# A change to a kernel

A Trainium2 kernel in raw Bass. Each change is traced through the code before it is run; then its result is given, and at the end why.

## The inputs

From the reference program:

~~~python
D_MODEL = 1024
BATCH = 1
SEQ = 1024
DEPTH = 1
CHUNK = 64
Q_BLOCK = 128
MLA_HEADS = 8
QK_NOPE_DIM = 64
QK_ROPE_DIM = 32
QK_HEAD_DIM = QK_NOPE_DIM + QK_ROPE_DIM
V_HEAD_DIM = 64
Q_LORA_RANK = 256
KV_LORA_RANK = 128
ROPE_THETA = 10000.0
CONV_WIDTH = D_MODEL // 2
CONV_KERNEL = 31
N_BRANCHES = 2
N_GROUPS = 4
EXPERTS_PER_GROUP = 8
N_EXPERTS = N_GROUPS * EXPERTS_PER_GROUP
TOP_K_IN_GROUP = 2
EXPERT_FF = 256
EPS = 1e-6
IN_SIZES = (Q_LORA_RANK, KV_LORA_RANK, QK_ROPE_DIM, 2 * CONV_WIDTH, N_BRANCHES * D_MODEL)
IN_COLS = sum(IN_SIZES)
IN_SPLITS = tuple(int(v) for v in np.cumsum(IN_SIZES)[:-1])
kernel_name = "hybrid_mla_conformer_hiermoe_block"
~~~

The reference program's inputs, by name, type and shape:

~~~text
x: float32 [1, 1024, 1024]
positions: int32 [1, 1024]
g_mix: float32 [1, 1024]
w_in: float32 [1, 1024, 3488]
g_q_lora: float32 [1, 256]
w_uq: float32 [1, 256, 768]
g_kv_lora: float32 [1, 128]
w_ukv: float32 [1, 128, 1024]
g_qk_q: float32 [1, 96]
g_qk_k: float32 [1, 96]
w_o_mla: float32 [1, 512, 1024]
w_dw: float32 [1, 31, 512]
b_dw: float32 [1, 512]
g_conv_ln: float32 [1, 512]
b_conv_ln: float32 [1, 512]
w_conv_out: float32 [1, 512, 1024]
b_gates: float32 [1, 2048]
w_out: float32 [1, 1024, 1024]
g_ffn: float32 [1, 1024]
w_group_router: float32 [1, 1024, 4]
b_group_router: float32 [1, 4]
w_expert_router: float32 [1, 1024, 32]
b_expert_router: float32 [1, 32]
w_e_gate: float32 [1, 32, 1024, 256]
w_e_up: float32 [1, 32, 1024, 256]
w_e_down: float32 [1, 32, 256, 1024]
~~~

## The kernel

This version passes the check below. Parts that the changes do not touch are left out, as marked.

~~~python
import concourse.bass as bass
from concourse import mybir
from contextlib import ExitStack
F32 = mybir.dt.float32
F32R = mybir.dt.float32r
BF16 = mybir.dt.bfloat16
I32 = mybir.dt.int32
U32 = mybir.dt.uint32
ALU = mybir.AluOpType
ACT = mybir.ActivationFunctionType
AX = mybir.AxisListType
P = 128
D = 1024
T = 1024
NTILE = T // P
KD = D // P
HEADS, NOPE, ROPE, VD = 8, 64, 32, 64
QK = NOPE + ROPE
HALF = ROPE // 2
QL, KVL = 256, 128
DOWN = QL + KVL + ROPE
CW = 512
NC = CW // P
TAPS = 31
PAD = TAPS - 1
NG, EPG, FF = 4, 8, 256
NE = NG * EPG
EPS = 1e-6
CHUNK = 64
MASKED = -1e30
THETA = 10000.0
MAXB = 2 * T // P + NE
SLOTS = 4
NBT = MAXB + SLOTS
GLU_UNITS = 2 * NC
GATE_UNITS = 2 * D // P
IN_UNITS = GLU_UNITS + GATE_UNITS
OUT_UNITS = D // P
TAPS_PER_UNIT = 7
LN_UNIT = 20
def build(nc, x, positions, g_mix, w_in, g_q_lora, w_uq, g_kv_lora, w_ukv, g_qk_q, g_qk_k,
# ... lines 42 to 44 left out
    K = 1024
    base = (nc.sbuf_base + 127) // 128 * 128
    at = {"top": base}
    def place(name, shape, dt, offset):
        return nc.alloc_sbuf_tensor_at(name, shape, dt, offset=offset)
    def room(nbytes):
        o = at["top"]
        at["top"] += (nbytes + 31) // 32 * 32
        assert at["top"] <= nc.sbuf_usable_end, at["top"]
        return o
    def small(name, shape, dt=F32):
        n = 2 if dt == BF16 else 4
        for s in shape[1:]:
            n *= s
        return place(name, shape, dt, room(n))
    R1 = room(64 * K)
    R2 = room(64 * K)
    R3 = room(32 * K)
    R6 = room(24 * K)
# ... lines 64 to 75 left out
    UW = T + PAD
    up = [place(f"up{c}", [P, UW], F32, o) for c, o in enumerate((R3 + 16 * K, R3 + 20 * K + 256, R2 + 48 * K, R2 + 56 * K))]
    sg = place("sg", [P, T], F32, R3 + 25 * K)
    QTO = room(8 * K)
# ... lines 80 to 98 left out
    x1 = place("x1", [P, NTILE, D], F32, R1)
# ... lines 100 to 104 left out
    WO = (R2, R2 + 24 * K, R1 + 32 * K, R6)
# ... lines 106 to 109 left out
    yb = [place(f"yb{i}", [P, D], F32, R3 + 4 * K * i) for i in range(2)]
    sil = place("sil", [P, FF], F32, R3 + 8 * K)
    mid = place("mid", [P, FF], F32, R3 + 9 * K)
    midT = place("midT", [P, 2, P], F32, R3 + 10 * K)
    yg = [place(f"yg{j}", [P, 2, D], F32, R2 + 8 * K * j) for j in range(NTILE)]
    On = small("On", [P, HEADS * VD])
    QDO = room(NTILE * DOWN * 4)
    qd = place("qd", [P, NTILE, DOWN], F32, QDO)
# ... lines 118 to 122 left out
    before = small("before", [P, P], BF16)
# ... lines 124 to 126 left out
    V_GM, V_BG, V_BD, V_GL, V_BL, V_GQ, V_GK, V_NQ, V_NK = 0, 8, 24, 28, 32, 36, 38, 39, 40
    NV = 41
# ... lines 129 to 158 left out
    s8 = [small(f"s8_{i}", [P, NTILE]) for i in range(6)]
    wt = small("wt", [P, 2, NTILE])
    pre = place("pre", [P, NTILE + 1, NE], F32, R3 + 17 * K)
    nb = small("nb", [P, NE])
    incl = small("incl", [P, NE])
# ... lines 164 to 169 left out
    plo_i = small("plo_i", [P, 2, NTILE], I32)
    phi = small("phi", [P, 2, NTILE])
    plo = small("plo", [P, 2, NTILE])
    yrow = small("yrow", [P, 2, NTILE])
    iop = place("iop", [P, P], F32, R6 + 6 * K)
    iob = place("iob", [P, NBT], F32, R6 + 6 * K + 512)
    ohp = place("ohp", [P, 2 * NTILE, P], F32, R6 + 8 * K)
    ohb = place("ohb", [P, 2 * NTILE, NBT], F32, R6 + 16 * K)
    down4 = small("down4", [P, NG])
    down32 = small("down32", [P, NE])
    io8 = small("io8", [P, 8])
    io4 = small("io4", [1, MAXB // SLOTS])
    cmpb = place("cmpb", [1, NBT, NE], F32, R2 + 32 * K)
    cmp4 = small("cmp4", [1, MAXB // SLOTS])
    bexp_f = small("bexp_f", [1, NBT])
    bexp = small("bexp", [1, NBT], I32)
    ntrip_f = small("ntrip_f", [1, 1])
    ntrip_i = small("ntrip_i", [1, 2], I32)
    one32 = small("one32", [P, NE])
    srow = small("srow", [P, NBT], I32)
    stok = small("stok", [P, NBT], I32)
    icol = [small(f"icol{i}", [P, 1], I32) for i in range(2)]
    rcol = [small(f"rcol{i}", [P, 1], I32) for i in range(2)]
    eps = small("eps", [P, 1])
    mhalf = small("mhalf", [P, 2, HEADS])
    tick_a, tick_d, tick_p = [small(f"tick_{e}", [1, 2]) for e in "adp"]
    h2_d = nc.dram_tensor("h2_rows", (T, D), F32, kind="Internal").ap()
    y_d = nc.dram_tensor("y_rows", (2 * T, D), F32, kind="Internal").ap()
    first_d = nc.dram_tensor("first", (2, P), F32, kind="Internal").ap()
    pb = nc.alloc_psum_tensor("pb", [P, 8, 512], F32)
    def banks(a, n):
        return pb[:, a:a + n, :].rearrange("p b f -> p (b f)")
    ctx = ExitStack()
    with ctx:
        ctx.enter_context(nc.allow_non_contiguous_dma(reason="small per-channel vectors"))
        def sem(name):
            return ctx.enter_context(nc.semaphore(name))
# ... lines 207 to 216 left out
        dch, ach, pch = sem("dve_chain"), sem("act_chain"), sem("pool_chain")
# ... lines 218 to 237 left out
        ohpb_ok, slot_ps, iota_ok = [sem(n) for n in ("slot_factors", "slot_ps", "iota_ok")]
        w_in0 = [sem(f"wgu_in{i}") for i in range(SLOTS)]
        w_in1 = [sem(f"wed_in{i}") for i in range(SLOTS)]
        ic_ok, hg_zero = sem("index_col"), sem("hg_zero")
        hg_in = [sem("hg_in0"), sem("hg_in1")]
        hgt_ps, hgt_ok, gu_ps, sil_ok, mid_ok, mt_ps, mt_ok, y_ps, y_a, y_d_ok = [sem(n) for n in
            ("hgT_ps", "hgT_ok", "gate_up", "silu", "mid", "midT_ps", "midT_ok", "y_ps", "y_sb_a", "y_sb_d")]
        y_out = [sem("y_out0"), sem("y_out1")]
        y_all = sem("y_all")
        wt_ok = sem("token_weights")
        yg_in = [sem(f"yg_in{j}") for j in range(NTILE)]
        ob_ok = sem("ob_ok")
        o_out = sem("o_out")
        x_v = x[0].rearrange("(j p) d -> j p d", p=P)
        out_v = out[0].rearrange("(j p) d -> j p d", p=P)
        win_v = w_in[0].rearrange("(k p) c -> p k c", p=P)
        wo_v = w_o_mla[0].rearrange("(k p) c -> p k c", p=P)
        wco_v = w_conv_out[0].rearrange("(k p) c -> p k c", p=P)
        def unit_col(u):
            if u < GLU_UNITS:
                return DOWN + (CW if u % 2 == 0 else 0) + (u // 2) * P
            return DOWN + 2 * CW + (u - GLU_UNITS) * P
        PREP = ["qdT", "q0", "q1", "kv0", "kv1", "qT0", "qT1", "kT0", "kT1"]
        GU_BANK = (2, 6)
        WOUT_ORDER = (4, 5, 6, 7, 0, 1, 2, 3)
        EARLY = ((NTILE - 1) * HEADS + 4, (NTILE - 1) * HEADS + 5)
        def slots(j, h, part):
            got = [("oT", j - 1)] if (h, part) == (2, 1) and j else []
            nxt = {(0, 0): "qdT", (0, 1): "q0", (1, 0): "q1", (1, 1): "kv0", (2, 0): "kv1",
                   (4, 1): "qT0", (5, 0): "qT1", (5, 1): "kT0", (6, 0): "kT1"}
            return got + ([(nxt[h, part], j + 1)] if j + 1 < NTILE and (h, part) in nxt else [])
# ... lines 269 to 276 left out
        def _(sp):
# ... lines 278 to 325 left out
                if j >= 1:
                    sp.wait_ge(h2_ok, j)
                    sp.dma_start(h2_d[(j - 1) * P:j * P, :], h2[:, (j - 1) % 2, :]).then_inc(h2_out[(j - 1) % 2], 16)
            sp.wait_ge(route_ok, 1)
            ntrip = sp.value_load(ntrip_i[0:1, 0:1], min_val=2, max_val=MAXB // SLOTS)
            def load_expert(b, e, used):
                if used is not None:
                    sp.wait_ge(gu_ps, used)
                sp.dma_start(wgu[b][:, :, 0:FF], w_e_gate[0][bass.ds(e, 1), :, :].rearrange("e (k p) f -> p (e k) f", p=P)).then_inc(w_in0[b], 16)
                sp.dma_start(wgu[b][:, :, FF:2 * FF], w_e_up[0][bass.ds(e, 1), :, :].rearrange("e (k p) f -> p (e k) f", p=P)).then_inc(w_in0[b], 16)
                if used is not None:
                    sp.wait_ge(y_ps, used)
                sp.dma_start(wed[b][:, :, :], w_e_down[0][bass.ds(e, 1), :, :].rearrange("e (k p) f -> p (e k) f", p=P)).then_inc(w_in1[b], 16)
            for q in range(SLOTS):
                if q == 1:
                    sp.wait_ge(hg_in[0], 16)
                if q == 2:
                    for i in range(2):
                        sp.wait_ge(h2_out[i], 16 * NTILE // 2)
                if q == 3:
                    sp.wait_ge(wt_ok, 1)
                load_expert(q, sp.value_load(bexp[0:1, q:q + 1], min_val=0, max_val=NE - 1), None)
            with sp.Fori(0, ntrip - 1) as i:
                for q in range(SLOTS):
                    e = sp.value_load(bexp[0:1, bass.ds(i * SLOTS + (q + SLOTS), 1)], min_val=0, max_val=NE - 1)
                    load_expert(q, e, i * SLOTS + (q + 1))
            sp.wait_ge(y_all, 2)
            y_v = y_d.rearrange("(j p c) d -> j p c d", p=P, c=2)
            for j in range(NTILE):
                sp.dma_start(yg[j][:, :, :], y_v[j]).then_inc(yg_in[j], 16)
            for j in range(NTILE):
                sp.wait_ge(ob_ok, j + 1)
                sp.dma_start(out_v[j], x1[:, j, :]).then_inc(o_out, 16)
            sp.wait_ge(o_out, 16 * NTILE)
        @block.gpsimd
        def _(pool):
            g = nc.gpsimd
            n = [0]
            def link(ins):
                n[0] += 1
                ins.then_inc(pch, 1)
                pool.wait_ge(pch, n[0])
            link(g.memset(ident[:, :], 0.0))
            g.affine_select(out=ident[:, :], in_=ident[:, :], compare_op=ALU.not_equal, fill=1.0, base=0,
                            pattern=[[-1, P]], channel_multiplier=1).then_inc(ident_ok, 1)
            g.memset(mean_w[:, :], 1.0 / CW)
            g.memset(tick_a[:, :], 0.0)
# ... lines 373 to 383 left out
            link(g.memset(mrow[:, :, :], 0.0))
            g.memset(mrow[:, 0, 0:CHUNK], 1.0)
            g.memset(mrow[:, 1, CHUNK:P], MASKED)
            g.iota(yrow[:, :, :], pattern=[[1, 2], [2 * P, NTILE]], base=-2 * T, channel_multiplier=2, allow_small_or_imprecise_dtypes=True)
            g.iota(down4[:, :], pattern=[[-1, NG]], base=NG, channel_multiplier=0, allow_small_or_imprecise_dtypes=True)
            g.iota(down32[:, :], pattern=[[-1, NE]], base=NE, channel_multiplier=0, allow_small_or_imprecise_dtypes=True)
            g.iota(io8[:, :], pattern=[[P, 8]], base=0, channel_multiplier=0, allow_small_or_imprecise_dtypes=True)
            g.iota(io4[:, :], pattern=[[SLOTS, MAXB // SLOTS]], base=0, channel_multiplier=0, allow_small_or_imprecise_dtypes=True).then_inc(consts, 1)
            def rstd(dst, src, count, power):
                link(g.tensor_scalar(dst, src, 1.0 / count, EPS, ALU.mult, ALU.add))
                return g.tensor_tensor(dst, dst, power, ALU.pow)
            for j in range(NTILE):
                pool.wait_ge(s_ss, j + 1)
                rstd(rs1[:, j:j + 1], ss1[:, j:j + 1], D, mhalf[:, 0, 0:1]).then_inc(s_rs, 1)
            pool.wait_ge(ss3_ok, NTILE)
            for c, width in enumerate((QL, KVL)):
                rstd(ss3[:, c, :], ss3[:, c, :], width, mhalf[:, 0, :]).then_inc(down_rs, 1)
            for t in range(NTILE):
                pool.wait_ge(head_ss, 2 * t + 1)
                link(rstd(ssh[:, 0, :], ssh[:, 0, :], QK, mhalf[:, 0, :]))
                link(g.tensor_tensor(qn[:, :, :], qn[:, :, :], ssh[:, 0, :].unsqueeze(2).broadcast_to([P, HEADS, QK]), ALU.mult))
                rot = qn[:, :, NOPE:QK]
                if t == 0:
                    pool.wait_ge(tab_ok, 1)
                g.tensor_tensor(tmpr[:, :, 0:HALF], rot[:, :, HALF:ROPE], rtab[:, 1, t:t + 1, 0:HALF].broadcast_to([P, HEADS, HALF]), ALU.mult)
                link(g.tensor_tensor(tmpr[:, :, HALF:ROPE], rot[:, :, 0:HALF], rtab[:, 1, t:t + 1, HALF:ROPE].broadcast_to([P, HEADS, HALF]), ALU.mult))
                link(g.tensor_tensor(rot, rot, rtab[:, 0, t:t + 1, :].broadcast_to([P, HEADS, ROPE]), ALU.mult))
                g.tensor_tensor(rot, rot, tmpr[:, :, :], ALU.add).then_inc(qk_ok, 1)
                pool.wait_ge(head_ss, 2 * t + 2)
                link(rstd(ssh[:, 1, :], ssh[:, 1, :], QK, mhalf[:, 0, :]))
                g.tensor_tensor(kn[:, :, 0:NOPE], kn[:, :, 0:NOPE], ssh[:, 1, :].unsqueeze(2).broadcast_to([P, HEADS, NOPE]), ALU.mult)
                g.tensor_tensor(kn[:, :, NOPE:QK], krr[:, t:t + 1, :].broadcast_to([P, HEADS, ROPE]),
                                ssh[:, 1, :].unsqueeze(2).broadcast_to([P, HEADS, ROPE]), ALU.mult).then_inc(qk_ok, 1)
            for j in range(NTILE):
                pool.wait_ge(ss7, j + 1)
                rstd(rs1[:, j:j + 1], ss1[:, j:j + 1], D, mhalf[:, 0, 0:1]).then_inc(rs7, 1)
            g.iota(iop[:, :], pattern=[[1, P]], base=0, channel_multiplier=0, allow_small_or_imprecise_dtypes=True)
            g.iota(iob[:, :], pattern=[[1, NBT]], base=0, channel_multiplier=0, allow_small_or_imprecise_dtypes=True).then_inc(iota_ok, 1)
            pool.wait_ge(a_ok, 1)
            for b in range(2):
                g.memset(hg[b][:, :], 0.0).then_inc(hg_zero, 1)
            for b in range(2):
                pool.dma_start(first_d[b:b + 1, :].rearrange("a p -> p a"), ident[:, 0:1]).then_inc(y_out[b], 16)
            for i in range(2):
                pool.wait_ge(h2_out[i], 16 * NTILE // 2)
            pool.wait_ge(route_ok, 1)
            ntrip = pool.value_load(ntrip_i[0:1, 0:1], min_val=2, max_val=MAXB // SLOTS)
            def gather(b, count):
                pool.wait_ge(ic_ok, count)
                pool.sem_inc(pch, 1)
                g.indirect_dma_start(out=hg[b][:, :], out_offset=None, in_=h2_d,
                                     in_offset=bass.IndirectOffsetOnAxis(ap=icol[b][:, 0:1].bitcast(U32), axis=0),
                                     bounds_check=T - 1, oob_is_err=False).then_inc(hg_in[b], 16)
            def scatter(b, count):
                pool.wait_ge(y_a, count + 1)
                pool.sem_inc(pch, 1)
                pool.wait_ge(y_d_ok, count + 1)
                pool.sem_inc(pch, 1)
                g.indirect_dma_start(out=y_d, out_offset=bass.IndirectOffsetOnAxis(ap=rcol[b][:, 0:1].bitcast(U32), axis=0),
                                     in_=yb[b][:, :], in_offset=None,
                                     bounds_check=2 * T - 1, oob_is_err=False).then_inc(y_out[b], 16)
            pool.wait_ge(hg_zero, 2)
            for k in range(SLOTS):
                gather(k % 2, k + 1)
            with pool.Fori(0, ntrip) as i:
                for q in range(SLOTS):
                    gather(q % 2, i * SLOTS + (q + SLOTS + 1))
                    scatter(q % 2, i * SLOTS + (q + 1))
            for b in range(2):
                pool.wait_ge(hg_in[b], ntrip * (8 * SLOTS) + 8 * SLOTS)
                pool.wait_ge(y_out[b], ntrip * (8 * SLOTS) + 16)
                pool.sem_inc(y_all, 1)
        @block.scalar
        def _(act):
# ... lines 458 to 462 left out
            def sumsq(j):
                act.wait_ge(x_in[j], 16)
                if j:
                    act.wait_ge(s_ss, j)
                a.activation(sqj[:, :], xs[:, j, :], ACT.Square, accum_out=ss1[:, j:j + 1]).then_inc(s_ss, 1)
            def down_out(j):
                act.wait_ge(dn_ps, j + 1)
                a.activation(qd[:, j, :], pb[:, 6 + j % 2, 0:DOWN], ACT.Copy).then_inc(dn_ev, 1)
                act.wait_ge(dn_ev, j + 1)
                if j:
                    act.wait_ge(ss3_ok, j)
                for s, (lo, hi) in enumerate(((0, QL), (QL, QL + KVL), (QL + KVL, DOWN))):
                    i = a.activation(sq3[:, lo:hi], qd[:, j, lo:hi], ACT.Square, accum_out=ss3[:, s, j:j + 1])
                i.then_inc(ss3_ok, 1)
# ... lines 477 to 489 left out
            def unit_hi(u):
                act.wait_ge(ws_in[u % 2], 16 * (u // 2 + 1) if u < IN_UNITS else 16 * (IN_UNITS // 2) + 32 * ((u - IN_UNITS) // 2 + 1))
                if u >= 2:
                    act.wait_ge(u_mm, u - 1)
                a.activation(ws[0][:, u % 2, :, :], ws_raw[:, u % 2, :, :], ACT.Copy).then_inc(u_hi, 1)
# ... lines 495 to 528 left out
            def misc(kind, t):
                s = at_stage[kind, t]
                M = pb[:, 7, :]
# ... lines 532 to 557 left out
            def exps(n):
                j, h = divmod(n, HEADS)
                w = (j + 1) * P
                act.wait_ge(mx_ok, n + 1)
                if n >= 2:
                    act.wait_ge(pt_ok, n - 1)
                a.activation(pr[:, n % 2, 0:w], banks(2 * (n % 2), 2)[:, 0:w], ACT.Exp,
                             bias=nmax[:, n % 2:n % 2 + 1], accum_out=rsum[:, j % 2, h:h + 1]).then_inc(ex_ok, 1)
# ... lines 566 to 589 left out
            def wout_half(k):
                if k in (0, 2):
                    act.wait_ge(u_mm, IN_UNITS + OUT_UNITS - 1 + k // 2)
                a.activation(wout_hi[k][:, :], wout[:, k, :], ACT.Copy).then_inc(wo_hi_ok, 1)
# ... lines 594 to 607 left out
            def half_two(j):
                act.wait_ge(h2t_ps, j + 1)
                if j >= 2:
                    act.wait_ge(lg_ps, j - 1)
                a.activation(h2T[:, j % 2, :, :], banks(4, 2).rearrange("p (k t) -> p k t", k=KD), ACT.Copy).then_inc(h2t_ok, 1)
            for j in range(NTILE):
                act.wait_ge(x1_ok, j + 1)
                if j:
                    act.wait_ge(ss7, j)
                a.activation(sq7[:, :], x1[:, j, :], ACT.Square, accum_out=ss1[:, j:j + 1]).then_inc(ss7, 1)
                if j >= 1:
                    half_two(j - 1)
            half_two(NTILE - 1)
            for k in range(2):
# ... lines 622 to 624 left out
                else:
                    a.activation(s8[3][:, :], s8[3][:, :], ACT.Exp).then_inc(r_exp, 1)
            act.wait_ge(route_ok, 1)
            ntrip = act.value_load(ntrip_i[0:1, 0:1], min_val=2, max_val=MAXB // SLOTS)
            with act.Fori(0, ntrip) as i:
                for q in range(SLOTS):
                    nth = i * SLOTS + (q + 1)
                    act.wait_ge(gu_ps, nth)
                    a.activation(sil[:, :], pb[:, GU_BANK[q % 2], 0:FF], ACT.Silu).then_inc(sil_ok, 1)
                    act.wait_ge(y_ps, nth)
                    act.wait_ge(y_out[q % 2], i * (8 * SLOTS) + 16 * (q // 2 + 1))
                    a.activation(yb[q % 2][:, 0:512], pb[:, 4, :], ACT.Copy).then_inc(y_a, 1)
        @block.vector
        def _(dve):
            v = nc.vector
            n = [0]
            def link(ins):
                n[0] += 1
                ins.then_inc(dch, 1)
                dve.wait_ge(dch, n[0])
            def diagonal(j):
                dve.wait_ge(s_rs, j + 1)
                v.tensor_scalar(diag[:, j % 2, :], ident[:, :], rs1[:, j:j + 1], None, ALU.mult).then_inc(s_xn, 1)
            dve.wait_ge(ident_ok, 1)
            diagonal(0)
# ... lines 650 to 659 left out
            def lo_half(j):
                dve.wait_ge(s_hi, j + 1)
                v.tensor_tensor(hT[1][:, :, j * P:(j + 1) * P], hp[:, j % 2, :, :],
                                hT[0][:, :, j * P:(j + 1) * P].bitcast(F32), ALU.subtract).then_inc(s_lo, 1)
# ... lines 664 to 677 left out
            def unit_lo(u):
                dve.wait_ge(u_hi, u + 1)
                if u >= 2:
                    dve.wait_ge(u_mm, u - 1)
                v.tensor_tensor(ws[1][:, u % 2, :, :], ws_raw[:, u % 2, :, :], ws[0][:, u % 2, :, :].bitcast(F32), ALU.subtract).then_inc(u_lo, 1)
            def tap(k):
                c, t = divmod(k, TAPS)
                w = dwc[:, t * NC + c:t * NC + c + 1]
                src = up[c][:, t:t + T]
                if t == 0:
                    link(v.tensor_scalar(cv[:, c, :], src, w, vcol[:, V_BD + c:V_BD + c + 1], ALU.mult, ALU.add))
                else:
                    i = v.scalar_tensor_tensor(out=cv[:, c, :], in0=src, scalar=w, in1=cv[:, c, :], op0=ALU.mult, op1=ALU.add)
                    if t < TAPS - 1:
                        link(i)
                    else:
                        i.then_inc(conv_done, 1)
            def rotary_angles():
# ... lines 696 to 699 left out
                TWO_PI = 6.283185307179586
# ... lines 701 to 708 left out
                PI = 3.1415925
# ... lines 710 to 717 left out
                def gain(w, half):
                    return gqk[:, w, NOPE + half * HALF:NOPE + (half + 1) * HALF].unsqueeze(1).broadcast_to([P, NTILE, HALF])
# ... lines 720 to 767 left out
            def misc(kind, t):
                s = at_stage[kind, t]
                M = pb[:, 7, :]
# ... lines 771 to 786 left out
            def rowmax(n):
                j, h = divmod(n, HEADS)
                dve.wait_ge(sc_ok, n + 1)
                if n >= 2:
                    dve.wait_ge(ex_ok, n - 1)
                v.tensor_reduce(out=nmax[:, n % 2:n % 2 + 1], in_=banks(2 * (n % 2), 2)[:, 0:(j + 1) * P],
                                axis=AX.X, op=ALU.max, negate=True).then_inc(mx_ok, 1)
# ... lines 794 to 825 left out
            def wout_rest(k, count):
                dve.wait_ge(wo_hi_ok, count)
                v.tensor_tensor(wout_lo[:, k, :], wout[:, k, :], wout_hi[k][:, :].bitcast(F32), ALU.subtract).then_inc(wo_lo_ok, 1)
            def merged_lo(c):
                dve.wait_ge(mg_hi_ok, c + 1)
                v.tensor_tensor(mg[1][:, c, :], gates[:, c, :], mg[0][:, c, :].bitcast(F32), ALU.subtract).then_inc(mg_lo_ok, 1)
# ... lines 832 to 847 left out
            def logits_out(j):
                dve.wait_ge(lg_ps, j + 1)
                v.tensor_copy(lg[:, j, :], pb[:, 6, 0:NG])
                v.tensor_copy(le[:, j, :], pb[:, 6, NG:NG + NE]).then_inc(lg_ok, 1)
# ... lines 852 to 867 left out
            def bc(t, n):
                return t.unsqueeze(2).broadcast_to([P, NTILE, n])
            def row(t, n):
                return t.unsqueeze(1).broadcast_to([P, NTILE, n])
# ... lines 872 to 880 left out
            for c in range(2):
# ... lines 882 to 887 left out
                if c == 0:
                    link(v.scalar_tensor_tensor(out=le[:, :, :], in0=oh[0][:, :, :], scalar=2 * MASKED, in1=le[:, :, :], op0=ALU.mult, op1=ALU.add))
            v.tensor_tensor(ab[:, :, :], oh[0][:, :, :], oh[1][:, :, :], ALU.add).then_inc(a_ok, 1)
            v.tensor_tensor(s8[3][:, :], s8[2][:, :], s8[1][:, :], ALU.subtract).then_inc(r_in, 1)
            dve.wait_ge(rc_ps, 1)
            v.memset(pre[:, 0, :], 0.0)
# ... lines 894 to 897 left out
            link(v.reduce_sum(nb[:, :], cmp8[:, :, :], axis=AX.X))
            link(v.tensor_tensor_scan(incl[:, :], one32[:, :], nb[:, :], 0.0, ALU.mult, ALU.add))
            dve.wait_ge(iota_ok, 1)
            link(v.tensor_tensor(cmpb[:, :, :], incl[0:1, :].unsqueeze(1).broadcast_to([1, NBT, NE]), iob[0:1, :].unsqueeze(2).broadcast_to([1, NBT, NE]), ALU.is_le))
            v.tensor_scalar(cmp4[:, :], io4[:, :], incl[0:1, NE - 1:NE], None, ALU.is_lt)
            link(v.reduce_sum(bexp_f[:, :], cmpb[:, :, :], axis=AX.X))
            v.tensor_scalar(bexp[:, :], bexp_f[:, :], float(NE - 1), None, ALU.min)
            link(v.reduce_sum(ntrip_f[:, :], cmp4[:, :], axis=AX.X))
            v.tensor_copy(ntrip_i[:, 0:1], ntrip_f[:, :])
            v.tensor_scalar(ntrip_i[:, 1:2], ntrip_f[:, :], 1.0, None, ALU.subtract).then_inc(route_ok, 1)
            v.tensor_tensor(rank[:, :, :], pb[:, 0, 0:NE * NTILE].rearrange("p (j e) -> p j e", j=NTILE), pre[:, 0:NTILE, :], ALU.add)
            link(v.tensor_tensor(b128[:, :], incl[:, :], nb[:, :], ALU.subtract))
# ... lines 910 to 919 left out
            link(v.tensor_copy(plo[:, :, :], plo_i[:, :, :]))
            def flat(t):
                return t.rearrange("p c j -> p (c j)").unsqueeze(2)
            def count(t, n):
                return t.unsqueeze(1).broadcast_to([P, 2 * NTILE, n])
            link(v.tensor_tensor(ohb[:, :, :], flat(phi[:, :, :]).broadcast_to([P, 2 * NTILE, NBT]), count(iob[:, :], NBT), ALU.is_equal))
            v.tensor_tensor(ohb[:, :, :], ohb[:, :, :], flat(yrow[:, :, :]).broadcast_to([P, 2 * NTILE, NBT]), ALU.mult)
            v.tensor_tensor(ohp[:, :, :], flat(plo[:, :, :]).broadcast_to([P, 2 * NTILE, P]), count(iop[:, :], P), ALU.is_equal).then_inc(ohpb_ok, 1)
            dve.wait_ge(slot_ps, 1)
            link(v.tensor_scalar(srow[:, :], pb[:, 6, 0:NBT], float(2 * T), None, ALU.add))
            link(v.tensor_single_scalar(stok[:, :], srow[:, :], 1, op=ALU.logical_shift_right))
            for b in range(2):
                v.tensor_scalar(icol[b][:, :], stok[:, b:b + 1], 0.0, None, ALU.add).then_inc(ic_ok, 1)
            dve.wait_ge(r_exp, 1)
            link(v.reduce_sum(s8[4][:, :], tg[:, :, :], axis=AX.X))
            dve.wait_ge(r_exp, 2)
            link(v.tensor_scalar(s8[5][:, :], s8[3][:, :], 1.0, None, ALU.add))
            link(v.tensor_tensor(s8[4][:, :], s8[4][:, :], s8[5][:, :], ALU.mult))
            link(v.reciprocal(wt[:, 0, :], s8[4][:, :]))
            v.tensor_tensor(wt[:, 1, :], wt[:, 0, :], s8[3][:, :], ALU.mult).then_inc(wt_ok, 1)
            ntrip = dve.value_load(ntrip_i[0:1, 0:1], min_val=2, max_val=MAXB // SLOTS)
            def gathered_T(b, count, col):
                dve.wait_ge(hgt_ps, count)
                v.tensor_copy(hgT[b][:, :, :], banks(0, 2).rearrange("p (k t) -> p k t", k=KD)).then_inc(hgt_ok, 1)
                v.tensor_scalar(icol[b][:, :], stok[:, bass.ds(col, 1)], 0.0, None, ALU.add).then_inc(ic_ok, 1)
            for k in range(2):
                gathered_T(k, k + 1, k + 2)
            with dve.Fori(0, ntrip) as i:
                for q in range(SLOTS):
                    b, nth = q % 2, i * SLOTS + (q + 1)
                    dve.wait_ge(sil_ok, nth)
                    v.tensor_tensor(mid[:, :], sil[:, :], pb[:, GU_BANK[b], FF:2 * FF], ALU.mult).then_inc(mid_ok, 1)
                    dve.wait_ge(mt_ps, nth)
                    v.tensor_copy(midT[:, :, :], pb[:, 3, 0:FF].rearrange("p (f t) -> p f t", f=2)).then_inc(mt_ok, 1)
                    gathered_T(b, i * SLOTS + (q + 3), i * SLOTS + (q + SLOTS))
                    dve.wait_ge(y_ps, nth)
                    dve.wait_ge(y_out[b], i * (8 * SLOTS) + 16 * (q // 2 + 1))
                    v.tensor_scalar(rcol[b][:, :], srow[:, bass.ds(i * SLOTS + q, 1)], 0.0, None, ALU.add)
                    v.tensor_copy(yb[b][:, 512:1024], pb[:, 5, :]).then_inc(y_d_ok, 1)
            dve.wait_ge(wt_ok, 1)
            for j in range(NTILE):
                dve.wait_ge(yg_in[j], 16)
                link(v.scalar_tensor_tensor(out=x1[:, j, :], in0=yg[j][:, 0, :], scalar=wt[:, 0, j:j + 1], in1=x1[:, j, :], op0=ALU.mult, op1=ALU.add))
                v.scalar_tensor_tensor(out=x1[:, j, :], in0=yg[j][:, 1, :], scalar=wt[:, 1, j:j + 1], in1=x1[:, j, :], op0=ALU.mult, op1=ALU.add).then_inc(ob_ok, 1)
        @block.tensor
        def _(pe):
            t_ = nc.tensor
            def three(out, w, m, start, stop):
                t_.matmul(out, w(0), m(0), start=start, stop=False)
                t_.matmul(out, w(0), m(1), start=False, stop=False)
                return t_.matmul(out, w(1), m(0), start=False, stop=stop)
# ... lines 971 to 975 left out
            t_.transpose(pb[:, 6, 64:64 + TAPS * NC], dwr[:, :], ident[0:TAPS * NC, 0:TAPS * NC])
            t_.transpose(pb[:, 6, 256:256 + NTILE], posf[:, :], ident[0:NTILE, 0:NTILE]).then_inc(vec_t, 1)
            def scaled_T(j):
                pe.wait_ge(s_xn, j + 1)
                pe.wait_ge(x_in[j], 16)
                if j >= 2:
                    pe.wait_ge(s_hp, j - 1)
                for k in range(KD):
                    i = t_.matmul(banks(2 * (j % 2), 2)[:, k * P:(k + 1) * P], xs[:, j, k * P:(k + 1) * P], diag[:, j % 2, :], start=True, stop=True)
                i.then_inc(s_xt, 1)
# ... lines 986 to 1019 left out
            def misc(kind, t):
                s = at_stage[kind, t]
                M = pb[:, 7, :]
# ... lines 1023 to 1047 left out
            def scores(n):
                j, h = divmod(n, HEADS)
                w = (j + 1) * P
                if h == 0:
                    pe.wait_ge(m_free, at_stage["kT1", j] + 1)
                if n >= 2:
                    pe.wait_ge(ex_ok, n - 1)
                S = banks(2 * (n % 2), 2)
                for f in range(0, w, 512):
                    e = min(w, f + 512)
                    t_.matmul(S[:, f:e], qT[0:QK, j % 2, h * P:(h + 1) * P], kT[0:QK, h, f:e], start=True, stop=(e < w))
                t_.matmul(S[:, w - P:w], mrow[0:1, 0, :], mrow[0:1, 1, :], start=False, stop=True).then_inc(sc_ok, 1)
            def probs_T(n):
                j, h = divmod(n, HEADS)
                pe.wait_ge(ex_ok, n + 1)
                if n >= 1:
                    pe.wait_ge(pt_d, n)
                    if (n - 1) // HEADS >= 4:
                        pe.wait_ge(pt_a, n - 4 * HEADS)
                for k in range(j + 1):
                    i = t_.transpose(banks(4, 2)[:, k * P:(k + 1) * P], pr[:, n % 2, k * P:(k + 1) * P], ident[:, :])
                i.then_inc(pt_ok, 1)
            def pv(n):
                j, h = divmod(n, HEADS)
                pe.wait_ge(pt_d, n + 1)
                if j >= 4:
                    pe.wait_ge(pt_a, n + 1 - 4 * HEADS)
                if h == 0 and j:
                    pe.wait_ge(on_ok, j)
                for k in range(j + 1):
                    i = t_.matmul(pb[:, 6, h * VD:(h + 1) * VD], pT[:, n % 2, k * P:(k + 1) * P], vv[:, k, h * VD:(h + 1) * VD], start=(k == 0), stop=(k == j))
                i.then_inc(pv_ok, 1)
# ... lines 1080 to 1113 left out
            def h2_T(j):
                pe.wait_ge(h2_ok, j + 1)
                if j >= 1:
                    pe.wait_ge(h2t_ok, j)
                for k in range(KD):
                    i = t_.transpose(banks(4, 2)[:, k * P:(k + 1) * P], h2[:, j % 2, k * P:(k + 1) * P], ident[:, :])
                i.then_inc(h2t_ps, 1)
            def logits(j):
                pe.wait_ge(h2t_ok, j + 1)
                if j >= 1:
                    pe.wait_ge(lg_ok, j)
                for k in range(KD):
                    t_.matmul(pb[:, 6, 0:NG + NE], h2T[:, j % 2, k, :], wr[:, k, :], start=(k == 0), stop=False)
                t_.matmul(pb[:, 6, 0:NG + NE], one_row[0:1, :], br[0:1, :], start=False, stop=True).then_inc(lg_ps, 1)
            for j in range(NTILE):
                if j >= 2:
# ... lines 1130 to 1146 left out
            A = ab[:, :, :].rearrange("p j e -> p (j e)")
            t_.matmul(pb[:, 0, 0:NE * NTILE], before[:, :], A, start=True, stop=True)
            t_.matmul(pb[:, 0, NE * NTILE:2 * NE * NTILE], ones_b[:, :], A, start=True, stop=True).then_inc(rc_ps, 1)
            pe.wait_ge(ohpb_ok, 1)
            for m in range(2 * NTILE):
                i = t_.matmul(pb[:, 6, 0:NBT], ohp[:, m, :], ohb[:, m, :], start=(m == 0), stop=(m == 2 * NTILE - 1))
            i.then_inc(slot_ps, 1)
            pe.wait_ge(route_ok, 1)
            pe.sem_inc(y_a, 1)
            pe.sem_inc(y_d_ok, 1)
            last = pe.value_load(ntrip_i[0:1, 1:2], min_val=1, max_val=MAXB // SLOTS - 1)
            def gather_T(b, gathers):
                pe.wait_ge(hg_in[b], gathers)
                for k in range(KD):
                    i = t_.transpose(banks(0, 2)[:, k * P:(k + 1) * P], hg[b][:, k * P:(k + 1) * P], ident[:, :])
                i.then_inc(hgt_ps, 1)
            def gate_up(q, i, hgts):
                pe.wait_ge(w_in0[q], i * 32 + 32)
                pe.wait_ge(hgt_ok, hgts)
                for k in range(KD):
                    m = t_.matmul(pb[:, GU_BANK[q % 2], :], hgT[q % 2][:, k, :], wgu[q][:, k, :], start=(k == 0), stop=(k == KD - 1))
                m.then_inc(gu_ps, 1)
            def finish(q, i):
                nth = i * SLOTS + (q + 1)
                pe.wait_ge(mid_ok, nth)
                for f in range(2):
                    m = t_.transpose(pb[:, 3, f * P:(f + 1) * P], mid[:, f * P:(f + 1) * P], ident[:, :])
                m.then_inc(mt_ps, 1)
                gather_T(q % 2, i * (8 * SLOTS) + 16 * (q // 2 + 2))
                pe.wait_ge(mt_ok, nth)
                pe.wait_ge(w_in1[q], i * 16 + 16)
                pe.wait_ge(y_a, nth)
                pe.wait_ge(y_d_ok, nth)
                for h in range(2):
# ... lines 1181 to 1196 left out
_INS = ["x", "positions", "g_mix", "w_in", "g_q_lora", "w_uq", "g_kv_lora", "w_ukv", "g_qk_q", "g_qk_k",
# ... lines 1198 to 1200 left out
_OUTS = [((1, T, D), "float32")]
def kernel(**inputs):
# ... lines 1203 to 1207 left out
    for name in _INS:
        a = np.ascontiguousarray(inputs[name])
        arrays[f"in_{name}"] = a
        args.append(nc.dram_tensor(f"in_{name}", a.shape, mybir.dt.from_np(a.dtype), kind="ExternalInput").ap())
    for i, (shape, dtype) in enumerate(_OUTS):
        args.append(nc.dram_tensor(f"out_{i}", shape, mybir.dt.from_np(np.dtype(dtype)), kind="ExternalOutput").ap())
# ... lines 1214 to 1217 left out
~~~

## The check

Each version is built for the chip and then run in the instruction-level simulator with its race detector on. The run must end, and the outputs must be finite and agree with the reference within bounds. A version can fail by a data race, a semaphore race, a deadlock, NaN or inf, wrong values, a read of memory that it has not written, or a refusal by the build. The simulator fills memory that was never written with NaN and refuses most reads of bytes that still belong to an earlier tile. The race detector takes semaphore waits and drains, with what follows from them, as order. Queue order serves between TensorE's matmuls and transposes, except in the row-tile case below; on another engine it does not order a compute instruction's write after an earlier compute instruction's read, whatever the distance. It also counts as data races, when nothing orders them, two engines on one PSUM bank and 32-partition quadrant, reads included; two matmuls from different row tiles of one tiling mode into one bank and quadrant; and two Pool instructions in which different Q7 cores both read or both write the same 16 partitions, the cores being counted from each operand's start partition. A wait on an engine's compute instruction covers its earlier compute instructions. Most reads of SBUF or PSUM bytes last written under another tensor's name are refused, padding included.

## Change 1, to the kernel above

~~~diff
--- before.py
+++ after.py
@@ -111,7 +111,6 @@
     sil = place("sil", [P, FF], F32, R3 + 8 * K)
     mid = place("mid", [P, FF], F32, R3 + 9 * K)
     midT = place("midT", [P, 2, P], F32, R3 + 10 * K)
-    yg = [place(f"yg{j}", [P, 2, D], F32, R2 + 8 * K * j) for j in range(NTILE)]
     On = small("On", [P, HEADS * VD])
     QDO = room(NTILE * DOWN * 4)
     qd = place("qd", [P, NTILE, DOWN], F32, QDO)
@@ -170,31 +169,32 @@
     plo_i = small("plo_i", [P, 2, NTILE], I32)
     phi = small("phi", [P, 2, NTILE])
     plo = small("plo", [P, 2, NTILE])
-    yrow = small("yrow", [P, 2, NTILE])
+    trow = small("trow", [P, NTILE])
     iop = place("iop", [P, P], F32, R6 + 6 * K)
     iob = place("iob", [P, NBT], F32, R6 + 6 * K + 512)
-    ohp = place("ohp", [P, 2 * NTILE, P], F32, R6 + 8 * K)
+    ohp = place("ohp", [P, 2 * NTILE, P], F32R, R6 + 8 * K)
     ohb = place("ohb", [P, 2 * NTILE, NBT], F32, R6 + 16 * K)
+    ohbt = place("ohbt", [P, 2 * NTILE, NBT], F32R, R6 + 20 * K)
     down4 = small("down4", [P, NG])
     down32 = small("down32", [P, NE])
     io8 = small("io8", [P, 8])
     io4 = small("io4", [1, MAXB // SLOTS])
-    cmpb = place("cmpb", [1, NBT, NE], F32, R2 + 32 * K)
+    cmpb = place("cmpb", [1, NBT, NE], F32, R3 + 20 * K)
     cmp4 = small("cmp4", [1, MAXB // SLOTS])
     bexp_f = small("bexp_f", [1, NBT])
     bexp = small("bexp", [1, NBT], I32)
     ntrip_f = small("ntrip_f", [1, 1])
     ntrip_i = small("ntrip_i", [1, 2], I32)
     one32 = small("one32", [P, NE])
-    srow = small("srow", [P, NBT], I32)
     stok = small("stok", [P, NBT], I32)
+    swt = small("swt", [P, NBT])
+    wcol = [small(f"wcol{i}", [P, 1]) for i in range(2)]
     icol = [small(f"icol{i}", [P, 1], I32) for i in range(2)]
     rcol = [small(f"rcol{i}", [P, 1], I32) for i in range(2)]
     eps = small("eps", [P, 1])
     mhalf = small("mhalf", [P, 2, HEADS])
     tick_a, tick_d, tick_p = [small(f"tick_{e}", [1, 2]) for e in "adp"]
     h2_d = nc.dram_tensor("h2_rows", (T, D), F32, kind="Internal").ap()
-    y_d = nc.dram_tensor("y_rows", (2 * T, D), F32, kind="Internal").ap()
     first_d = nc.dram_tensor("first", (2, P), F32, kind="Internal").ap()
     pb = nc.alloc_psum_tensor("pb", [P, 8, 512], F32)
     def banks(a, n):
@@ -245,9 +245,7 @@
         y_out = [sem("y_out0"), sem("y_out1")]
         y_all = sem("y_all")
         wt_ok = sem("token_weights")
-        yg_in = [sem(f"yg_in{j}") for j in range(NTILE)]
-        ob_ok = sem("ob_ok")
-        o_out = sem("o_out")
+        x1_out, bexp_ok, wc_ok, stok_ok, swt_ps = [sem(n) for n in ("x1_out", "block_experts", "weight_col", "slot_tokens", "slot_weights_ps")]
         x_v = x[0].rearrange("(j p) d -> j p d", p=P)
         out_v = out[0].rearrange("(j p) d -> j p d", p=P)
         win_v = w_in[0].rearrange("(k p) c -> p k c", p=P)
@@ -326,6 +324,7 @@
                 if j >= 1:
                     sp.wait_ge(h2_ok, j)
                     sp.dma_start(h2_d[(j - 1) * P:j * P, :], h2[:, (j - 1) % 2, :]).then_inc(h2_out[(j - 1) % 2], 16)
+                    sp.dma_start(out_v[j - 1], x1[:, j - 1, :]).then_inc(x1_out, 16)
             sp.wait_ge(route_ok, 1)
             ntrip = sp.value_load(ntrip_i[0:1, 0:1], min_val=2, max_val=MAXB // SLOTS)
             def load_expert(b, e, used):
@@ -343,20 +342,14 @@
                     for i in range(2):
                         sp.wait_ge(h2_out[i], 16 * NTILE // 2)
                 if q == 3:
-                    sp.wait_ge(wt_ok, 1)
+                    sp.wait_ge(stok_ok, 1)
                 load_expert(q, sp.value_load(bexp[0:1, q:q + 1], min_val=0, max_val=NE - 1), None)
+            sp.wait_ge(bexp_ok, 1)
             with sp.Fori(0, ntrip - 1) as i:
                 for q in range(SLOTS):
                     e = sp.value_load(bexp[0:1, bass.ds(i * SLOTS + (q + SLOTS), 1)], min_val=0, max_val=NE - 1)
                     load_expert(q, e, i * SLOTS + (q + 1))
             sp.wait_ge(y_all, 2)
-            y_v = y_d.rearrange("(j p c) d -> j p c d", p=P, c=2)
-            for j in range(NTILE):
-                sp.dma_start(yg[j][:, :, :], y_v[j]).then_inc(yg_in[j], 16)
-            for j in range(NTILE):
-                sp.wait_ge(ob_ok, j + 1)
-                sp.dma_start(out_v[j], x1[:, j, :]).then_inc(o_out, 16)
-            sp.wait_ge(o_out, 16 * NTILE)
         @block.gpsimd
         def _(pool):
             g = nc.gpsimd
@@ -384,7 +377,7 @@
             link(g.memset(mrow[:, :, :], 0.0))
             g.memset(mrow[:, 0, 0:CHUNK], 1.0)
             g.memset(mrow[:, 1, CHUNK:P], MASKED)
-            g.iota(yrow[:, :, :], pattern=[[1, 2], [2 * P, NTILE]], base=-2 * T, channel_multiplier=2, allow_small_or_imprecise_dtypes=True)
+            g.iota(trow[:, :], pattern=[[P, NTILE]], base=-T, channel_multiplier=1, allow_small_or_imprecise_dtypes=True)
             g.iota(down4[:, :], pattern=[[-1, NG]], base=NG, channel_multiplier=0, allow_small_or_imprecise_dtypes=True)
             g.iota(down32[:, :], pattern=[[-1, NE]], base=NE, channel_multiplier=0, allow_small_or_imprecise_dtypes=True)
             g.iota(io8[:, :], pattern=[[P, 8]], base=0, channel_multiplier=0, allow_small_or_imprecise_dtypes=True)
@@ -434,21 +427,24 @@
                 g.indirect_dma_start(out=hg[b][:, :], out_offset=None, in_=h2_d,
                                      in_offset=bass.IndirectOffsetOnAxis(ap=icol[b][:, 0:1].bitcast(U32), axis=0),
                                      bounds_check=T - 1, oob_is_err=False).then_inc(hg_in[b], 16)
-            def scatter(b, count):
+            def scatter(b, count, before):
                 pool.wait_ge(y_a, count + 1)
                 pool.sem_inc(pch, 1)
                 pool.wait_ge(y_d_ok, count + 1)
                 pool.sem_inc(pch, 1)
-                g.indirect_dma_start(out=y_d, out_offset=bass.IndirectOffsetOnAxis(ap=rcol[b][:, 0:1].bitcast(U32), axis=0),
-                                     in_=yb[b][:, :], in_offset=None,
-                                     bounds_check=2 * T - 1, oob_is_err=False).then_inc(y_out[b], 16)
+                pool.wait_ge(y_out[1 - b], before)
+                pool.sem_inc(pch, 1)
+                g.indirect_dma_start(out=out[0], out_offset=bass.IndirectOffsetOnAxis(ap=rcol[b][:, 0:1].bitcast(U32), axis=0),
+                                     in_=yb[b][:, :], in_offset=None, compute_op=ALU.add,
+                                     bounds_check=T - 1, oob_is_err=False).then_inc(y_out[b], 16)
             pool.wait_ge(hg_zero, 2)
             for k in range(SLOTS):
                 gather(k % 2, k + 1)
+            pool.wait_ge(x1_out, 16 * NTILE)
             with pool.Fori(0, ntrip) as i:
                 for q in range(SLOTS):
                     gather(q % 2, i * SLOTS + (q + SLOTS + 1))
-                    scatter(q % 2, i * SLOTS + (q + 1))
+                    scatter(q % 2, i * SLOTS + (q + 1), i * (8 * SLOTS) + 16 * ((q + 1) // 2 + 1))
             for b in range(2):
                 pool.wait_ge(hg_in[b], ntrip * (8 * SLOTS) + 8 * SLOTS)
                 pool.wait_ge(y_out[b], ntrip * (8 * SLOTS) + 16)
@@ -632,8 +628,8 @@
                     act.wait_ge(gu_ps, nth)
                     a.activation(sil[:, :], pb[:, GU_BANK[q % 2], 0:FF], ACT.Silu).then_inc(sil_ok, 1)
                     act.wait_ge(y_ps, nth)
-                    act.wait_ge(y_out[q % 2], i * (8 * SLOTS) + 16 * (q // 2 + 1))
-                    a.activation(yb[q % 2][:, 0:512], pb[:, 4, :], ACT.Copy).then_inc(y_a, 1)
+                    act.wait_ge(wc_ok, nth)
+                    a.activation(yb[q % 2][:, 0:512], pb[:, 4, :], ACT.Copy, scale=wcol[q % 2][:, :]).then_inc(y_a, 1)
         @block.vector
         def _(dve):
             v = nc.vector
@@ -898,10 +894,13 @@
             link(v.reduce_sum(nb[:, :], cmp8[:, :, :], axis=AX.X))
             link(v.tensor_tensor_scan(incl[:, :], one32[:, :], nb[:, :], 0.0, ALU.mult, ALU.add))
             dve.wait_ge(iota_ok, 1)
-            link(v.tensor_tensor(cmpb[:, :, :], incl[0:1, :].unsqueeze(1).broadcast_to([1, NBT, NE]), iob[0:1, :].unsqueeze(2).broadcast_to([1, NBT, NE]), ALU.is_le))
+            def block_experts(lo, hi):
+                n = hi - lo
+                link(v.tensor_tensor(cmpb[:, lo:hi, :], incl[0:1, :].unsqueeze(1).broadcast_to([1, n, NE]), iob[0:1, lo:hi].unsqueeze(2).broadcast_to([1, n, NE]), ALU.is_le))
+                link(v.reduce_sum(bexp_f[:, lo:hi], cmpb[:, lo:hi, :], axis=AX.X))
+                return v.tensor_scalar(bexp[:, lo:hi], bexp_f[:, lo:hi], float(NE - 1), None, ALU.min)
             v.tensor_scalar(cmp4[:, :], io4[:, :], incl[0:1, NE - 1:NE], None, ALU.is_lt)
-            link(v.reduce_sum(bexp_f[:, :], cmpb[:, :, :], axis=AX.X))
-            v.tensor_scalar(bexp[:, :], bexp_f[:, :], float(NE - 1), None, ALU.min)
+            block_experts(0, SLOTS)
             link(v.reduce_sum(ntrip_f[:, :], cmp4[:, :], axis=AX.X))
             v.tensor_copy(ntrip_i[:, 0:1], ntrip_f[:, :])
             v.tensor_scalar(ntrip_i[:, 1:2], ntrip_f[:, :], 1.0, None, ALU.subtract).then_inc(route_ok, 1)
@@ -922,21 +921,26 @@
                 return t.rearrange("p c j -> p (c j)").unsqueeze(2)
             def count(t, n):
                 return t.unsqueeze(1).broadcast_to([P, 2 * NTILE, n])
+            v.tensor_tensor(ohp[:, :, :], flat(plo[:, :, :]).broadcast_to([P, 2 * NTILE, P]), count(iop[:, :], P), ALU.is_equal)
             link(v.tensor_tensor(ohb[:, :, :], flat(phi[:, :, :]).broadcast_to([P, 2 * NTILE, NBT]), count(iob[:, :], NBT), ALU.is_equal))
-            v.tensor_tensor(ohb[:, :, :], ohb[:, :, :], flat(yrow[:, :, :]).broadcast_to([P, 2 * NTILE, NBT]), ALU.mult)
-            v.tensor_tensor(ohp[:, :, :], flat(plo[:, :, :]).broadcast_to([P, 2 * NTILE, P]), count(iop[:, :], P), ALU.is_equal).then_inc(ohpb_ok, 1)
-            dve.wait_ge(slot_ps, 1)
-            link(v.tensor_scalar(srow[:, :], pb[:, 6, 0:NBT], float(2 * T), None, ALU.add))
-            link(v.tensor_single_scalar(stok[:, :], srow[:, :], 1, op=ALU.logical_shift_right))
-            for b in range(2):
-                v.tensor_scalar(icol[b][:, :], stok[:, b:b + 1], 0.0, None, ALU.add).then_inc(ic_ok, 1)
+            for c in range(2):
+                i = v.tensor_tensor(ohbt[:, c * NTILE:(c + 1) * NTILE, :], ohb[:, c * NTILE:(c + 1) * NTILE, :], trow[:, :].unsqueeze(2).broadcast_to([P, NTILE, NBT]), ALU.mult)
+            i.then_inc(ohpb_ok, 1)
             dve.wait_ge(r_exp, 1)
             link(v.reduce_sum(s8[4][:, :], tg[:, :, :], axis=AX.X))
             dve.wait_ge(r_exp, 2)
             link(v.tensor_scalar(s8[5][:, :], s8[3][:, :], 1.0, None, ALU.add))
             link(v.tensor_tensor(s8[4][:, :], s8[4][:, :], s8[5][:, :], ALU.mult))
             link(v.reciprocal(wt[:, 0, :], s8[4][:, :]))
-            v.tensor_tensor(wt[:, 1, :], wt[:, 0, :], s8[3][:, :], ALU.mult).then_inc(wt_ok, 1)
+            dve.wait_ge(slot_ps, 1)
+            link(v.tensor_scalar(stok[:, :], pb[:, 6, 0:NBT], float(T), None, ALU.add))
+            for b in range(2):
+                v.tensor_scalar(icol[b][:, :], stok[:, b:b + 1], 0.0, None, ALU.add).then_inc(ic_ok, 1)
+            link(v.tensor_tensor(wt[:, 1, :], wt[:, 0, :], s8[3][:, :], ALU.mult))
+            v.tensor_tensor(ohb[:, :, :], ohb[:, :, :], flat(wt[:, :, :]).broadcast_to([P, 2 * NTILE, NBT]), ALU.mult).then_inc(wt_ok, 1)
+            block_experts(SLOTS, NBT).then_inc(bexp_ok, 1)
+            dve.wait_ge(swt_ps, 1)
+            v.tensor_copy(swt[:, :], pb[:, 7, 0:NBT]).then_inc(stok_ok, 1)
             ntrip = dve.value_load(ntrip_i[0:1, 0:1], min_val=2, max_val=MAXB // SLOTS)
             def gathered_T(b, count, col):
                 dve.wait_ge(hgt_ps, count)
@@ -952,15 +956,12 @@
                     dve.wait_ge(mt_ps, nth)
                     v.tensor_copy(midT[:, :, :], pb[:, 3, 0:FF].rearrange("p (f t) -> p f t", f=2)).then_inc(mt_ok, 1)
                     gathered_T(b, i * SLOTS + (q + 3), i * SLOTS + (q + SLOTS))
+                    dve.wait_ge(y_out[b], i * (8 * SLOTS) + 16 * (q // 2 + 1))
+                    v.tensor_scalar(rcol[b][:, :], stok[:, bass.ds(i * SLOTS + q, 1)], 0.0, None, ALU.add)
+                    v.tensor_scalar(wcol[b][:, :], swt[:, bass.ds(i * SLOTS + q, 1)], 1.0, None, ALU.mult).then_inc(wc_ok, 1)
+                    dve.wait_ge(wc_ok, nth)
                     dve.wait_ge(y_ps, nth)
-                    dve.wait_ge(y_out[b], i * (8 * SLOTS) + 16 * (q // 2 + 1))
-                    v.tensor_scalar(rcol[b][:, :], srow[:, bass.ds(i * SLOTS + q, 1)], 0.0, None, ALU.add)
-                    v.tensor_copy(yb[b][:, 512:1024], pb[:, 5, :]).then_inc(y_d_ok, 1)
-            dve.wait_ge(wt_ok, 1)
-            for j in range(NTILE):
-                dve.wait_ge(yg_in[j], 16)
-                link(v.scalar_tensor_tensor(out=x1[:, j, :], in0=yg[j][:, 0, :], scalar=wt[:, 0, j:j + 1], in1=x1[:, j, :], op0=ALU.mult, op1=ALU.add))
-                v.scalar_tensor_tensor(out=x1[:, j, :], in0=yg[j][:, 1, :], scalar=wt[:, 1, j:j + 1], in1=x1[:, j, :], op0=ALU.mult, op1=ALU.add).then_inc(ob_ok, 1)
+                    v.tensor_scalar(yb[b][:, 512:1024], pb[:, 5, :], wcol[b][:, :], None, ALU.mult).then_inc(y_d_ok, 1)
         @block.tensor
         def _(pe):
             t_ = nc.tensor
@@ -1149,8 +1150,12 @@
             t_.matmul(pb[:, 0, NE * NTILE:2 * NE * NTILE], ones_b[:, :], A, start=True, stop=True).then_inc(rc_ps, 1)
             pe.wait_ge(ohpb_ok, 1)
             for m in range(2 * NTILE):
-                i = t_.matmul(pb[:, 6, 0:NBT], ohp[:, m, :], ohb[:, m, :], start=(m == 0), stop=(m == 2 * NTILE - 1))
+                i = t_.matmul(pb[:, 6, 0:NBT], ohp[:, m, :], ohbt[:, m, :], start=(m == 0), stop=(m == 2 * NTILE - 1))
             i.then_inc(slot_ps, 1)
+            pe.wait_ge(wt_ok, 1)
+            for m in range(2 * NTILE):
+                i = t_.matmul(pb[:, 7, 0:NBT], ohp[:, m, :].bitcast(F32), ohb[:, m, :], start=(m == 0), stop=(m == 2 * NTILE - 1))
+            i.then_inc(swt_ps, 1)
             pe.wait_ge(route_ok, 1)
             pe.sem_inc(y_a, 1)
             pe.sem_inc(y_d_ok, 1)
~~~

### Trace

1. Hunks in order.
 - `yg` and `yrow` go; `trow` [P,8] comes.
 - `ohp` becomes F32R; `ohbt` is F32R at R6+20K.
 - `cmpb` moves from R2+32K to R3+20K.
 - `srow` and `y_d` go; `swt` and two `wcol` come.
 - Semaphores `yg_in`, `ob_ok`, `o_out` go; `x1_out`, `bexp_ok`, `wc_ok`, `stok_ok`, `swt_ps` come.
 - SP writes x1 tiles to `out`; slot 3 waits `stok_ok`; the expert loop waits `bexp_ok`; the final combine goes.
 - Pool accumulates into `out[0]`, with a wait on the other `y_out`.
 - ACT scales by `wcol` and waits `wc_ok` in place of `y_out`.
 - DVE splits `block_experts`, makes `ohbt`, `swt`, `wcol`, and loses its tail.
 - PE adds a second 16-matmul group into bank 7.

2. Sizes. MAXB=16+32=48 and NBT=52. `ohp` is 16·128·4=8192 bytes, R6+8K to 16K. `ohb` is 16·52·4=3328, R6+16K to 19.25K. `ohbt` spans R6+20K to 23.25K, inside the 24K region. `cmpb` is 52·32·4=6656, R3+20K to 26.5K; the printed `pre` ends at R3+18.125K and `midT` at R3+11K. `sg` and `up[1]` overlap it, but they belong to the convolution, long finished. The places of `hg` and `hgT` are left out, so nothing is claimed from them.

3. Is `cmpb` free of the expert loads? WO puts slots 0 and 1 in R2, slot 2 at R1+32K and slot 3 in R6. The second `block_experts(SLOTS, NBT)` runs after `route_ok`, when slot 0 and 1 loads may be in flight; R3+20K is in none of them. It reads `iob` in R6, and slot 3 loads only after `stok_ok`, incremented later on DVE and therefore covering it.

4. Does slot 3 still wait for every R6 reader? PE reads `ohp` and `ohbt` (done by `slot_ps`), then `ohp` and `ohb` (done by `swt_ps`). DVE waits on both before `v.tensor_copy(swt...)` increments `stok_ok`. All readers are behind it.

5. Early experts. `block_experts(0, SLOTS)` links the comparison and the sum; the write of bexp[0:4] is unlinked, but `route_ok` comes from a later DVE instruction. Unlinked `cmp4` is covered by the links before `ntrip_f` reads it. SP reads bexp[0:4] first and entries from 4 only after `bexp_ok`. DVE meanwhile writes [4:52], disjoint bytes. The last index read is (ntrip-2)·4+3+4, at most 47.

6. Token numbers. `trow` = 128j+p-1024, from -1024 to -1. Flattened order is "(c j)", and each half of `ohbt` multiplies the same eight columns, so both choices give the token. Does F32R harm this? Magnitudes to 1023 need 10 significant bits and 1024 is a power of two; the kernel splits values into F32R high and low parts, so F32R is narrower than fp32. The Trainium skill does not give its width; a 10-bit integer would need a format coarser than usual to fail. Each slot sums one nonzero product. An empty slot gives 0+T=1024, above `bounds_check=T - 1`, hence skipped by gather and scatter. Old `srow>>1` gave the same.

7. DVE ordering round `ohb`. `ohb` is linked before the `ohbt` products; `ohp` precedes that link. The in-place `ohb *= wt` writes bytes the `ohbt` products read: the links on `s8[4]`, `s8[5]` and `stok` lie between and wait for later DVE instructions, covering the reads. `wt[:, 1]` is linked before use. PE reads `ohb` only after `wt_ok`. This closes.

8. Bank 7. `misc` used `pb[:, 7, :]` on ACT and DVE. PE writes it after `wt_ok`; DVE reached that after `r_exp` 2, which covers all earlier ACT work, and `wt_ok` covers earlier DVE work. DVE reads bank 6 for `stok` after `slot_ps`. The copy of bank 7 follows `swt_ps`. GU_BANK 6 for q=1 needs `hgt_ok`, incremented after the `stok` read. No two engines meet on a bank. The first matmul has start at m=0, last stop at m=15.

9. Preamble deadlock? PE: `ohpb_ok`, group one, `wt_ok`, group two. DVE: `ohpb_ok`, `r_exp` (ACT needs only `r_in` and such), `slot_ps`, `wt_ok`, `bexp_ok`, `swt_ps`. No cycle. SP slot 1 waits `hg_in[0]`, which Pool supplies after `ic_ok` 1, set before `swt_ps` is needed. Pool's `x1_out` 128 comes from SP's eight DMAs, issued before `route_ok` is waited on.

10. Is x1 whole when SP sends it? SP waits `h2_ok` j, and h2 tile j-1 is made from x1 tile j-1 after `x1_ok` and `ss7`; its lines are partly left out. The same loop yields the eight h2 rows that `h2_out` counts 4 per parity, so eight x1 DMAs total 128. Nothing printed later writes x1; slot 2 starts at R1+32K, where x1 ends.

11. `y_out` counts for scatter. Initial 16 each. i=0: q0 waits y_out[1]≥16; q1 waits y_out[0]≥32 (scatter 0); q2 waits y_out[1]≥32 (scatter 1); q3 waits y_out[0]≥48 (scatter 2). i=1, q0: 32+16=48 on y_out[1], scatter 3. i=1, q3: 32+48=80 on y_out[0]: initial, q0, q2, q0, q2 =5·16. The last trip repeats the pattern. Each accumulate waits for the one before, and two in flight never share a semaphore. The Trainium skill warns that an accumulate beside another access to the same bytes loses data; this chain meets that. Tokens in one block belong to one expert and each token picks two different experts, so valid indices are unique. The first accumulate follows `x1_out` 128.

12. Moved waits. ACT lost `y_out` but waits `wc_ok` nth, which DVE increments after `y_out[b]`; so `yb[b]` is free. `wcol[b]` is rewritten two blocks later, after that `y_out`, whose scatter waited `y_a` and `y_d_ok` nth+1 (PE seeds one each), so both readers finished. `rcol` precedes `wc_ok`, and `dve.wait_ge(wc_ok, nth)` covers the `wcol` read. Is `swt` visible in trip one? `hgt_ok`, `gu_ps`, `sil_ok` chain back to DVE from a later instruction, so the copy is covered.

13. Loop deadlock? DVE at nth waits for scatter nth-2, which stands behind gather nth+2 and needs `ic_ok` nth+2, already given before `gathered_T` of nth. Scatter nth-2 also needs scatter nth-3. No cycle. The highest `stok` column is ntrip·4+3, at most 51.

14. Operand rules. ACTIVATE takes a [128,1] scale pointer with PSUM input. DVE's bank 5 with an SBUF scalar has one PSUM tensor. fp32 accumulate is issued from GpSimd, where accumulation is allowed. The F32R group has both operands F32R; the second bitcasts `ohp` and uses F32 on both sides. Semaphores fall in number. `swt` is fp32, so weights stay precise, zero for empty slots.

15. Removed tail: SP's `o_out` wait is replaced by `y_all`, which follows full `y_out` counts, 32·ntrip+16 on each: initial plus two per trip.

16. No fault is found. The riskiest access is the accumulating scatter into `out[0]`, closed by `pool.wait_ge(y_out[1 - b], before)` and `pool.wait_ge(x1_out, 16 * NTILE)`. Residual doubt lies in unseen placements near R3+20K and R6+20K. The forecast is a pass.

Verdict before the run: it passes the check (chance of passing: 80 in 100).

### Result

The version passed the check.

## Why change 1 passed

A near version failed with a data race:

~~~text
RaceCondition: Single-core race (core 0)
WRITE(wgu1_100) without proper synchronization with prior op READ(cmpb_193) which is DVE instruction #565, but this WRITE is only synchronized with DVE instructions through #560. The current op is SDMA packets on HWDGE queue of SP (qSPDynamicHW) engines 0,1,2,3,4,5,6,7,8,9,10,11,12,13,14,15 (#92 on engine 0).
Prior Instruction I-3158 : DVE TensorReduce wait:S[dve_chain]>=201 out=[dt.float32@bexp_f_195_set+4:[[52, 1], [1, 48]]] in=[dt.float32@cmpb_193_set+128:[[1664, 1], [32, 48], [1, 32]]] op=AluOpType.add axis=AxisListType.X  update:S[dve_chain]++1
[cut]
~~~

From that version to this one:

~~~diff
--- before.py
+++ after.py
@@ -180,5 +180,5 @@
     io8 = small("io8", [P, 8])
     io4 = small("io4", [1, MAXB // SLOTS])
-    cmpb = place("cmpb", [1, NBT, NE], F32, R2 + 32 * K)
+    cmpb = place("cmpb", [1, NBT, NE], F32, R3 + 20 * K)
     cmp4 = small("cmp4", [1, MAXB // SLOTS])
     bexp_f = small("bexp_f", [1, NBT])
~~~

The easiest break is the scratch for the late half of the expert table. Before the change, all `cmpb` work finished before `route_ok`, which SP awaits before any expert load. Now `block_experts(SLOTS, NBT)` runs after `route_ok`, while SP loads slots 0 and 1. What keeps it right is `cmpb = place("cmpb", [1, NBT, NE], F32, R3 + 20 * K)`, outside all four `WO` regions.

The near version differs only in that offset, `R2 + 32 * K`. `WO` puts slot 1 at R2+24K; `wgu` holds 8·512·4 = 16384 bytes, so it likely covers R2+24K to R2+40K, and the 6656 bytes of `cmpb` at R2+32K fall inside. The message names the pair: the `wgu1` write against the TensorReduce reading `cmpb` from element 128 = 4·32, which is the call from `SLOTS`.

Slot 1 waits only for `hg_in[0]`, whose gather follows the first `ic_ok`. Counting back from #565 through the is_le comparison, the `ohb` product, `wt[:, 1]` and `icol[1]` gives `icol[0]` as #560, the message's limit. The deciding rule is the checker's: overlapping accesses of a DMA and an engine's compute instruction, one of them a write, need an order made by waits or drains, with what follows from them. `bexp_ok` comes too late, since SP waits for it after the four initial loads.

On a chip. No chip run of this version is shown, and a pass in the simulator leaves that open.

The trace in hindsight. The forecast was right. Step 3 decided it: slots 0 and 1 may be loading during the second `block_experts`, and "R3+20K is in none of them"; the near run confirms that this was the live risk.

Of the placements printed, step 2 omits one overlap: `up[0]` runs 4216 bytes from R3+16K, 120 bytes into `cmpb`. Like `sg` and `up[1]`, it belongs to the convolution.

The recounted `y_out` values (16, 32, 32, 48, then 48 and 80), bexp index 47 and stok column 51 hold. Step 10 rested partly on left-out x1 and h2 lines, and step 6 guessed the F32R width. The pass settles, for the checker, the doubts over placements near R3+20K and R6+20K and those token values.

To carry over. When part of a computation moves past the semaphore that releases weight loads, check that its scratch buffer lies outside every region those loads fill, or that each such load waits for its last reader.
